# A change to a kernel

A Trainium2 kernel in raw Bass. Each change is traced through the code before it is run; then its result is given, and at the end why.

## The inputs

From the reference program:

~~~python
D_MODEL = 1024
BATCH = 1
SEQ = 1024
DEPTH = 1
N_MEM = 256
RWKV_HEAD = 64
RWKV_WIDTH = D_MODEL
RWKV_HEADS = RWKV_WIDTH // RWKV_HEAD
DECAY_LORA = 64
AAA_LORA = 64
VRES_LORA = 32
RWKV_GN_EPS = 64e-5
CONV_WIDTH = D_MODEL
CONV_KERNEL = 31
LN_EPS = 1e-5
MEM_HEADS = 4
MEM_WIDTH = D_MODEL
MEM_HEAD_DIM = MEM_WIDTH // MEM_HEADS
N_BRANCH = 3
RMS_EPS = 1e-6
SHIFT_SIZES = (RWKV_WIDTH, RWKV_WIDTH, RWKV_WIDTH, DECAY_LORA, AAA_LORA)
REST_SIZES = (RWKV_WIDTH, 2 * CONV_WIDTH, CONV_WIDTH, MEM_WIDTH, MEM_WIDTH, N_BRANCH * D_MODEL)
RWKV_SHIFT = sum(SHIFT_SIZES)
N_IN = RWKV_SHIFT + sum(REST_SIZES)
_first_inputs = first_inputs
_narrow_inputs = first_inputs
DEPTH_2 = 2
GLA_HEADS = 4
GLA_DK = 32
GLA_DV = 64
GLA_RANK = 16
GLA_GATE_TEMP = 16.0
DIFF_HEADS = 4
DIFF_HD = 64
DIFF_DV = 2 * DIFF_HD
HGRN_HEADS = 4
HGRN_DK = 64
HGRN_DV = 64
CHUNK = 16
Q_BLOCK = 128
ROPE_THETA = 10000.0
EPS = 1e-6
F_FLOOR = 1e-30
GLA_W = GLA_HEADS * GLA_DV
IN_W = sum(IN_SIZES)
def setup_inputs(seed=0):
    out = dict(first_inputs(seed))
    for name, value in second_inputs(seed + 1).items():
        if name != "x":
            out[name + "_2"] = value
    return out
def setup_inputs(seed=0):
    import zlib
    import numpy as np
    out = dict(_drawn_inputs(seed))
    spreads = {}
    factors = {'norm_pre_2': 2.986,
     'norm_post_2': 6.221,
     'gla_wa2_fwd_2': 7.369,
     'gla_ba_fwd_2': 8.0,
     'gla_wa2_bwd_2': 7.09,
     'gla_ba_bwd_2': 8.0,
     'gla_norm_2': 8.0,
     'diff_lq1_2': 8.0,
     'diff_lk1_2': 8.0,
     'diff_lq2_2': 6.663,
     'diff_lk2_2': 8.0,
     'diff_norm_2': 8.0,
     'hgrn_lb_logits_2': 7.618,
     'hgrn_norm_2': 8.0}
    for name, (base, spread) in spreads.items():
        noise = np.random.default_rng([zlib.crc32(name.encode()), seed]).standard_normal(out[name].shape)
        drawn = base * np.exp(spread * noise) if base else spread * noise
        out[name] = __import__('jax').numpy.asarray(drawn.astype(out[name].dtype))
    for name, factor in factors.items():
        out[name] = (out[name] * factor).astype(out[name].dtype)
    return out
~~~

## The kernel

This version passes the check below. Parts that the changes do not touch are left out, as marked.

~~~python
import itertools
import numpy as np
import concourse.bass as bass
from concourse import mybir
S = 1024
D = 1024
NMEM = 256
CB = 64
NCH = S // CB
NT = 8
C05 = float(np.exp(-0.5))
CONV_K = 31
VECS = {}
def vec_layout():
    at = 0
# ... lines 16 to 28 left out
C_ID, C_ONE, C_BLK, C_PERM = 1632, 1760, 1888, 2016
# ... lines 30 to 33 left out
        self.count, self.at, self.known = {}, {}, None
    def again(self):
        self.known, self.at, self.count = self.at, {}, {}
    def up(self, sem, name, key, by):
        if sem not in self.sems:
            self.sems[sem] = self.ctx.enter_context(self.nc.semaphore(sem))
        self.count[sem] = self.count.get(sem, 0) + by
        assert (name, key) not in self.at, (name, key)
        self.at[name, key] = self.sems[sem], self.count[sem]
        return self.at[name, key]
# ... lines 44 to 55 left out
    def wait_ge(self, sem, value):
        if value and self.most.get(id(sem), 0) < value:
            self.e.wait_ge(sem, value)
            self.most[id(sem)] = value
# ... lines 60 to 64 left out
    def up(self, name, *key):
        self.own = self.sig.up(f"{self.name}_{self.stage}", name, key, 1)
        return self.own[0], 1
# ... lines 68 to 72 left out
        self.order, self.slot, self.before, self.back = 0, {}, {}, {}
        self.kept = {}
    def take(self, use, size=1, among=None):
        lo, hi = among or (0, len(self.taken))
        kept = [j for u in self.kept.values() for j in u]
        first = min((i for i in range(lo, hi, size) if not any(j in kept for j in range(i, i + size))),
                    key=lambda i: max(o for o, _ in self.taken[i:i + size]))
        self.order += 1
        self.slot[use] = first
        self.before[use] = [u for _, u in self.taken[first:first + size] if u is not None]
        self.taken[first:first + size] = [(self.order, use)] * size
    def keep(self, use, size):
        self.kept[use] = range(self.slot[use], self.slot[use] + size)
    def leave(self, use):
        del self.kept[use]
    def give(self, use, *signals):
        self.back[use] = signals
    def free(self, use):
        return [s for u in dict.fromkeys(self.before[use]) for s in self.back.get(u, ())]
class Filler:
    def __init__(self, g):
        self.g, self.live, self.owed = g, True, 0.0
    def step(self, n=1.0):
        self.owed += n
        while self.owed >= 1 and self.live:
            self.owed -= 1
            try:
                next(self.g)
            except StopIteration:
                self.live = False
    def finish(self):
        while self.live:
            self.step()
def run(g):
    for _ in g:
        pass
def weave(main, *fillers):
    for stage in main:
        for f, *n in fillers:
            f.step(n[min(stage or 0, len(n) - 1)])
def build(nc, ctx, A, out):
# ... lines 114 to 118 left out
    MUL, ADD, SUB, MAX, MIN = ALU.mult, ALU.add, ALU.subtract, ALU.max, ALU.min
# ... lines 120 to 125 left out
    END1, END2 = CS1, CS1 + C_ID
    TMP = BOT
    arena = ctx.enter_context(nc.sbuf_tensor("arena", [128, TOP], f32))
# ... lines 129 to 133 left out
    def sl(o, n):
        return arena[:, o:o + n]
    def cols3(ap, a):
        return ap.rearrange("p (a b) -> p a b", a=a)
# ... lines 138 to 143 left out
    BA = cols3(sl(0, 8192), 8)
# ... lines 145 to 147 left out
    def V(name, i=0):
        c = VECS[name] + i
        return vec[:, c:c + 1]
    EPS6, EPSGN, EPSLN, L12 = (V("eps", i) for i in range(4))
    ident = cst[:, C_ID:C_ID + 128]
    ones = cst[:, C_ONE:C_ONE + 128]
    blk = cst[:, C_BLK:C_BLK + 128]
    perm = cst[:, C_PERM:C_PERM + 128]
# ... lines 156 to 169 left out
    ET = LB + 13312
# ... lines 171 to 174 left out
    small = ET + 12544
# ... lines 176 to 199 left out
    cos, sin = sl(T2, 1024), sl(T2 + 1024, 1024)
# ... lines 201 to 204 left out
    F0 = T2 + 3712
    masks = [maskf[:, 128 * i:128 * i + 128].bitcast(i32) for i in range(8)]
    XR = BC
    AT = sl(8192, 4096)
    V3 = cols3(sl(12288, 2048), 8)
    TT = [sl(14336, 512), sl(14848, 512)]
    qq = sl(15360, 1024)
    QF = [sl(17408, 1024), sl(16384, 1024)]
    KG = [sl(18432, 1024), sl(19456, 1024)]
# ... lines 214 to 224 stand in the diff
    sig = Signals(nc, ctx)
    at = sig.of
    ps = Slots(8)
    side_s, grid_s = Slots(2), Slots(4)
    def bank(use, n=512):
        i = ps.slot[use]
        return psum[:, 512 * i:512 * i + n]
    def pair(use):
        return bank(use, 1024)
    LOWER, UPPER = (0, 4), (4, 8)
    plan = []
    PROJ, DOT = {}, {}
    def do(*step):
        plan.append(step)
    def P(key, src, h, n=S, m=128, back=False, among=LOWER, deep=2):
        PROJ[key] = (src, h, n, m, back)
        steps = (n + 511) // 512 * 8 * (1 if h is None else 3)
        deep = deep if h is None else 3 * deep
        for part in range(steps // deep):
            yield
            if part == 0:
                do("load", key)
                ps.take(("proj", key), 2, among)
                ps.keep(("proj", key), 2)
            do("proj", key, part * deep, part * deep + deep)
        ps.leave(("proj", key))
    def one(step, use, among):
        ps.take(use, 1, among)
        do(*step)
    def two(step, use, among=LOWER):
        ps.take(use, 2, among)
        do(*step)
# ... lines 257 to 296 left out
        for lv in range(6):
# ... lines 298 to 368 left out
        for ct in range(NT):
# ... lines 370 to 384 left out
    def stat(tag, n, among=LOWER):
# ... lines 386 to 402 left out
    other = Filler(side())
# ... lines 404 to 408 left out
    for ct in range(NT + 1):
        states = Filler(chain(ct - 1) if ct else iter(()))
        ahead = live["ahead"] = Filler(early(ct + 1) if ct + 1 < NT else iter(()))
        if ct < NT:
            do("eye", ct)
        for _ in late(ct) if ct < NT else range(21):
# ... lines 415 to 432 left out
        for ct in range(NT):
# ... lines 434 to 458 left out
        for ct in range(8):
            yield from P(("km", ct), A["w_mem_kv"][ct], None, n=NMEM, among=UPPER)
            do("km", ct)
        for ct in range(8):
# ... lines 463 to 484 left out
    ahead = Filler(conv_norm())
    weave(merge(0, "w_proj_rwkv", None), (ahead, 0.5))
    ahead.finish()
    ahead = Filler(memory())
# ... lines 489 to 494 left out
        for ct in range(NT):
# ... lines 496 to 503 left out
        do("split", "y", k)
    closing("fin", A["w_out"], "y")
# ... lines 506 to 558 stand in the diff
                    one(("kt", L, t, d, g), ("kt", L, t, d, g), LOWER)
                yield
                one(("st", L, t, d), ("st", L, t, d), LOWER)
# ... lines 562 to 616 stand in the diff
        for k in range(8):
# ... lines 618 to 627 stand in the diff
        closing(f"post{L}", A["w_out_2"][L], f"m{L}")
        for ct in range(NT):
# ... lines 630 to 632 left out
    for stage, names in (
            ("weights", "load proj split"), ("stat", "stat_sq stat_add stat_sum stat_end norm_x norm_fin norm_pre close resid"),
            ("keys", "init shift lo_tanh ksq ksum kn kn2 lora_load lora lsig cs kh rkh bsum powers bon ar bk"),
            ("solve", "G eye prep vt ta sx sxe sp sq sqe bt"), ("chain", "decay w0 tu mr dd y0 ch ys"), ("groups", "gmean gsub gvar gnorm gaff gout"),
# ... lines 637 to 645 stand in the diff
    place_w, place_s, before_w, before_s = {}, {}, {}, {}
    free_w, free_s = [(i, None) for i in range(NST)], [(i, None) for i in range(NSP)]
# ... lines 648 to 676 left out
    def tensor_program(pe):
        def mm(o, l, r, start=True, stop=True):
            return pe.e.matmul(o, l, r, start=start, stop=stop)
        def tr(o, i, idn=None):
            return pe.e.matmul(o, i, ident if idn is None else idn, start=True, stop=True, is_transpose=True)
        def cleared(use):
            for s in ps.free(use):
                pe.wait_ge(*at(*s))
        def proj(key, first, last):
            if PROJ[key][1] is None:
                return plain(key, first, last)
            _, h, n, m, _ = PROJ[key]
# ... lines 689 to 709 left out
        def plain(key, first, last):
            _, _, n, m, back = PROJ[key]
# ... lines 712 to 740 left out
        def sums(use, name, mat, src):
            cleared(use)
            o = pair(use)
            mm(o[:, 0:512], mat, src[:, 0:512])
            mm(o[:, 512:1024], mat, src[:, 512:1024]).then_inc(*pe.up(name, *use))
# ... lines 746 to 937 left out
        def sv_turn(L, t, i):
# ... lines 939 to 943 left out
            x.then_inc(*pe.up("sv_turn", L, t, i))
        def ga_up(L, d):
            use = ("ga_up", L, d)
            cleared(use)
            pe.wait_ge(*at("ga", L))
            pe.wait_ge(*at("small_in", L))
            for c in (0, 512):
                x = mm(pair(use)[:, c:c + 512], wa2[0:32, 128 * d:128 * d + 128], ks[0:32, c:c + 512])
# ... lines 952 to 975 stand in the diff
                    pe.wait_ge(*at("qf_pool", L, t))
# ... lines 977 to 991 stand in the diff
            pe.wait_ge(*at("grow_dve", L, t, 6))
            pe.wait_ge(*at("grow_pool", L, t, 6))
            for c in range(4 * g, 4 * g + 4):
                x = tr(bank(use)[:, 128 * (c % 4):128 * (c % 4) + 128], KG[d][:, 128 * c:128 * c + 128])
            x.then_inc(*pe.up("kt", L, t, d, g))
        def st(L, t, d):
            nh, dk = heads(t)
# ... lines 999 to 1006 left out
        def so(L, t, p, c0):
            nh, dk = heads(t)
# ... lines 1009 to 1013 left out
            for c in range(c0, c0 + 2):
                cc = slice(128 * c, 128 * c + 128)
# ... lines 1016 to 1022 left out
            if c0 == 6:
                x.then_inc(*pe.up("so", L, t, p))
        def so_sum(L, t, p):
            pe.wait_ge(*at("so_sq", L, t, p))
            sums(("so_sum", L, t, p), "sums", blk, KG[p])
        def dv_turn(L, h):
            use = ("dv_turn", L, h)
# ... lines 1030 to 1041 stand in the diff
                for c in range(2):
# ... lines 1043 to 1049 stand in the diff
            use = ("dt", L, h, q, g)
            cleared(use)
            pe.wait_ge(*at("dw", L, h, q))
            for s in range(4):
                k = 4 * g + s
                x = tr(bank(use)[:, 128 * s:128 * s + 128], EX[q % 2][:, 128 * k:128 * k + 128])
            x.then_inc(*pe.up("dt", L, h, q, g))
        def dv(L, h, q):
            use = ("dv", L, h, q)
            cleared(use)
# ... lines 1060 to 1070 stand in the diff
                    dv_turn=dv_turn, rope=rope, qk=qk_, dt=dt, dv=dv, do_sum=do_sum)
        for name, *a in plan:
# ... lines 1073 to 1076 left out
    STAT = {
# ... lines 1078 to 1087 left out
    def stat_acc(tag):
        n, _, _, acc = STAT[tag]
# ... lines 1090 to 1112 left out
        L = int(tag[1])
# ... lines 1114 to 1128 left out
    def scalar_program(act):
        def f(o, i, func, bias=0.0, scale=1.0):
            return act.seq.activation(o, i, func, bias=bias, scale=scale)
# ... lines 1132 to 1146 left out
        def stat_sq(tag, k):
            n, src, bufs, _ = STAT[tag]
# ... lines 1149 to 1174 left out
        def stat_end(tag):
            n, _, _, rs = STAT[tag]
# ... lines 1177 to 1382 left out
        def small(L):
# ... lines 1384 to 1395 left out
        def sv_copy(L, t, i):
# ... lines 1397 to 1400 left out
        def sv_turn(L, t, i):
# ... lines 1402 to 1405 left out
        def sq_copy(L, t):
# ... lines 1407 to 1410 left out
        def sk_copy(L):
# ... lines 1412 to 1416 left out
        def ga_copy(L):
# ... lines 1418 to 1421 left out
        def ga_gate(L, d):
# ... lines 1423 to 1426 left out
            f(a, a, AF.Ln, bias=1.0).then_inc(*act.up("ga_ln", L, d))
            act.wait_ge(*at("ga_min", L, d))
            f(z, z, AF.Exp, scale=1.0 / 16).then_inc(*act.up("gate", L, 0, d))
        def hz_gate(L, t, d):
            p = ("proj", ("hz", L, t, d))
            act.wait_ge(*at(*p))
            f(KG[d], pair(p), AF.Sigmoid, scale=-1.0).then_inc(*act.up("hz_k", L, t, d))
            f(GG[d], pair(p), AF.Sigmoid).then_inc(*act.up("hz_g", L, t, d))
            ps.give(p, ("hz_g", L, t, d))
# ... lines 1436 to 1447 stand in the diff
            f(half(k, 1, m), half(KG[1], 1, m), AF.Copy).then_inc(*act.up("xk", L, t, lv))
# ... lines 1449 to 1455 stand in the diff
            return (qq, ks)[p] if t == 0 else BA[:, 5 + t, :]
        def so_copy(L, t, p):
            use = ("so", L, t, p)
            act.wait_ge(*at(*use))
            f(so_dst(t, p), pair(use), AF.Copy).then_inc(*act.up("so_copy", L, t, p))
            ps.give(use, ("so_copy", L, t, p))
            f(KG[p], so_dst(t, p), AF.Square).then_inc(*act.up("so_sq", L, t, p))
        def so_norm(L, t, p):
            use = ("so_sum", L, t, p)
            act.wait_ge(*at("sums", *use))
            f(KG[p], pair(use), AF.Ln, bias=EPS6, scale=1.0 / 64).then_inc(*act.up("so_ln", L, t, p))
            ps.give(use, ("so_ln", L, t, p))
            f(KG[p], KG[p], AF.Exp, scale=-0.5).then_inc(*act.up("so_rs", L, t, p))
        def sg_out(L, t, p):
            pr = ("proj", ("sg", L, t, p))
            act.wait_ge(*at(*pr))
            act.wait_ge(*at("so_norm", L, t, p))
            f(KG[p], pair(pr), AF.Sigmoid).then_inc(*act.up("sg_sig", L, t, p))
        def dv_copy(L, h):
# ... lines 1475 to 1513 stand in the diff
                act.wait_ge(*at("dv", L, h, q - 1))
            elif h:
                act.wait_ge(*at("dv", L, h - 1, 7))
            else:
# ... lines 1518 to 1548 stand in the diff
                act.stage = STAGE[name]
                does[name](*a)
    def last_spill(i):
        return [u for u in side_s.slot if side_s.slot[u] == i and u[0] not in ("glu", "gs")][-1]
    def vector_program(dve):
        def tt(o, a, b, op):
            return dve.seq.tensor_tensor(o, a, b, op)
        def stt(o, a, s, b, op0, op1):
            return dve.seq.scalar_tensor_tensor(o, a, s, b, op0, op1)
# ... lines 1558 to 1795 left out
        def norm_pre(L, k):
# ... lines 1797 to 1800 left out
        def small(L):
            lam_init = 0.8 - 0.6 * float(np.exp(-0.3 * L))
# ... lines 1803 to 1828 left out
        def ga_gate(L, d):
# ... lines 1830 to 1835 left out
        def hz_gate(L, t, d):
            hx = t - 1
# ... lines 1838 to 1841 left out
            ts(GG[d], GG[d], omlb, lbv, MUL, ADD).then_inc(*dve.up("hz_f", L, t, d))
            ts(GG[d], GG[d], 1e-30, None, MAX).then_inc(*dve.up("gate", L, t, d))
        def ks_(L, t):
            dve.wait_ge(*at("KG", L, t, 1))
            if t == 0:
                dve.wait_ge(*at("ga_up", L, 1))
# ... lines 1848 to 1876 stand in the diff
            tt(tree(0, lv + 1, True).unsqueeze(2), T[:, :, 0:1], T[:, :, 1:2], MUL).then_inc(*dve.up("grow_dve", L, t, lv))
        def st(L, t, d):
            use = ("st", L, t, d)
# ... lines 1880 to 1896 left out
        def so_norm(L, t, p):
            o = so_dst(t, p)
            dve.wait_ge(*at("so_rs", L, t, p))
            stt(o, o, V("gla_norm_2" if t == 0 else "hgrn_norm_2", L), KG[p], MUL, MUL).then_inc(*dve.up("so_norm", L, t, p))
        def sg_out(L, t, p):
# ... lines 1902 to 1905 left out
            tt(o, o, KG[p], MUL).then_inc(*dve.up("sg_out", L, t, p))
        def rope(L, h, i):
# ... lines 1908 to 1918 stand in the diff
            dve.seq.reduce_max(s[:, c:c + 1], pair(use), AX.X).then_inc(*dve.up("dmax0", L, h, q, c))
            ts(s[:, 2 + c:3 + c], s[:, c:c + 1], -0.125, None, MUL).then_inc(*dve.up("dmax", L, h, q, c))
        def dw(L, h, q):
            z = q % 2
            s = DST[:, 16 * z:16 * z + 16]
            dve.wait_ge(*at("dexp", L, h, q, 1))
            dve.seq.reciprocal(s[:, 6:8], s[:, 4:6]).then_inc(*dve.up("dw_rec", L, h, q))
            tt(s[:, 8:9], s[:, 7:8], sc[:, 4:5], MUL).then_inc(*dve.up("dw_lam", L, h, q))
            ts(EX[z], EX[z], s[:, 6:7], None, MUL).then_inc(*dve.up("dw0", L, h, q))
            stt(EX[z], EX[2], s[:, 8:9], EX[z], MUL, ADD).then_inc(*dve.up("dw", L, h, q))
# ... lines 1929 to 1942 stand in the diff
                dve.wait_ge(*at("xr_in", L))
                tt(BB[:, ct, :], BB[:, ct, :], STAT[f"post{L}"][3], MUL).then_inc(*dve.up("resid_mul_dve", L, ct))
                tt(XR[:, ct, :], XR[:, ct, :], BB[:, ct, :], ADD).then_inc(*dve.up("resid_dve", L, ct))
# ... lines 1946 to 1953 stand in the diff
                dve.stage = STAGE[name]
                does[name](*a)
    def pool_program(pool):
        def tt(o, a, b, op):
            return pool.seq.tensor_tensor(o, a, b, op)
        def init():
            pool.seq.memset(U[:, 0:32], 0.0).then_inc(*pool.up("U0pad"))
# ... lines 1961 to 2038 left out
        def qf(L, t):
            pool.wait_ge(*at("qq", L, t))
            pool.wait_ge(*at("gate", L, t, 1))
            tt(QF[1], qq, GG[1], MUL).then_inc(*pool.up("qf_pool", L, t))
# ... lines 2043 to 2058 stand in the diff
                pool.wait_ge(*at("xr_in", L))
                tt(BB[:, ct, :], BB[:, ct, :], STAT[f"post{L}"][3], MUL).then_inc(*pool.up("resid_mul_pool", L, ct))
                tt(XR[:, ct, :], XR[:, ct, :], BB[:, ct, :], ADD).then_inc(*pool.up("resid_pool", L, ct))
        does = dict(init=init, load=load, split=split, cs=cs, kh=kh, bk=bk, eye=eye, decay=decay, prep=prep, sx=sx, sxe=sxe, gnorm=gnorm, gaff=gaff, merge=merge,
                    uout=uout, qf=qf, grow=grow, rope=rope, resid=resid)
# ... lines 2064 to 2067 left out
    def tree(d, lv, new=False):
        a = (GG, TT)[lv % 2][d][:, 0:1024 >> lv]
        return a if new else a.rearrange("p (b two) -> p b two", two=2)
    def sync_program(sp):
# ... lines 2072 to 2076 left out
        def load(key):
            src, h, _, m, _ = PROJ[key]
# ... lines 2079 to 2114 left out
        def small_load(L):
            if L:
                sp.wait_ge(*at("ga_up", L - 1, 1))
                sp.wait_ge(*at("small", L - 1))
            sp.e.dma_start(wa2[0:32, :], A["wa2"][L]).then_inc(*sp.land("small_in", L, 0))
            sp.e.dma_start(lamv, A["lam"][L]).then_inc(*sp.land("small_in", L))
        def sg_out(L, t, p):
            if t == 0:
# ... lines 2123 to 2129 stand in the diff
        def xr_load(L):
            sp.wait_ge(*at("sg_out", L, 2, 0))
            sp.wait_ge(*at("dg_out", L, 3))
            sp.wait_ge(*at("dv", L, 3, 7))
# ... lines 2134 to 2158 left out
    with nc.Block() as block:
        @block.tensor
        def _(e):
            tensor_program(Queue(e, sig, "pe"))
        @block.scalar
        def _(e):
            scalar_program(Queue(e, sig, "act"))
        @block.vector
        def _(e):
            vector_program(Queue(e, sig, "dve"))
        @block.gpsimd
        def _(e):
            pool_program(Queue(e, sig, "pool"))
        @block.sync
        def _(e):
            sync_program(Queue(e, sig, "sp"))
def constants():
# ... lines 2176 to 2192 left out
    cos, sin = np.cos(ang).astype(np.float32), np.sin(ang).astype(np.float32)
    c2 = np.concatenate([np.concatenate([cos] * 4, 0), np.concatenate([-sin, sin, -sin, sin], 0)], 1)
    mk = np.zeros((128, 1024), np.int32)
# ... lines 2196 to 2207 left out
def kernel(**inputs):
# ... lines 2209 to 2211 left out
    I = {k: np.asarray(v) for k, v in inputs.items()}
# ... lines 2213 to 2215 left out
    c1, c2, mk = constants()
# ... lines 2217 to 2237 left out
        "w_in_2": np.stack([tiles(np.concatenate([w2[i][:, 0:768], w2[i][:, 800:]], 1)) for i in range(2)]),
# ... lines 2239 to 2243 left out
    A, feed = {}, {}
    for name, a in arrays.items():
        a = np.ascontiguousarray(a)
        feed[f"in_{name}"] = a
        A[name] = nc.dram_tensor(f"in_{name}", a.shape, mybir.dt.from_np(a.dtype), kind="ExternalInput").ap()
# ... lines 2249 to 2254 left out
~~~

## The check

Each version is built for the chip and then run in the instruction-level simulator with its race detector on. The run must end, and the outputs must be finite and agree with the reference within bounds. A version can fail by a data race, a semaphore race, a deadlock, NaN or inf, wrong values, a read of memory that it has not written, or a refusal by the build. The simulator fills memory that was never written with NaN and refuses most reads of bytes that still belong to an earlier tile.

## Change 1, to the kernel above

~~~diff
--- before.py
+++ after.py
@@ -214,11 +214,12 @@
     GG = [sl(20480, 1024), sl(21504, 1024)]
     ks = sl(22528, 1024)
     WT = sl(23552, 1024)
-    qk = [sl(0, 1024), sl(1024, 1024)]
     EX = [sl(F0 + 1024 * i, 1024) for i in range(3)]
-    VD = cols3(sl(F0 + 3072, 1024), 8)
+    VD = [cols3(sl(F0 + 3072, 1024), 8), cols3(sl(F0 + 4160, 1024), 8)]
     DST = sl(F0 + 4096, 64)
-    assert F0 + 4160 <= END2
+    PX = sl(F0 + 5184, 1024)
+    QK = [[sl(0, 1024), sl(1024, 1024)], [sl(F0 + 6208, 1024), sl(F0 + 7232, 1024)]]
+    assert F0 + 8256 <= END2
     KINDS = ("o", "cu", "cg", "mg", "q", "g0", "g1", "g2")
     scr = {k: nc.dram_tensor(f"scr_{k}", (8, 128, 1024), f32, kind="Internal").ap() for k in KINDS + ("x",)}
     scr_mix = nc.dram_tensor("scr_mix", (2, 128, 1024), f32, kind="Internal").ap()
@@ -506,53 +507,56 @@
     for ct in range(NT):
         do("norm_fin", ct)
     do("consts2")
+    def held(step, use):
+        ps.take(use, 2, LOWER)
+        ps.keep(use, 2)
+        do(*step)
     def scan(L):
         w = A["w_in_2"][L]
         for t in range(3):
             gla, hx = t == 0, max(t - 1, 0)
             nh = 4 if gla else 2
             for i, ct in enumerate((2, 3) if gla else (28 + hx,)):
-                yield from P(("sv", L, t, i), w[ct], f"p{L}")
+                yield from P(("sv", L, t, i), w[ct], f"p{L}", deep=4)
                 do("sv_copy", L, t, i)
                 yield
                 two(("sv_turn", L, t, i), ("sv_turn", L, t, i))
-            yield from P(("sq", L, t), w[0 if gla else 22 + hx], f"p{L}")
+            yield from P(("sq", L, t), w[0 if gla else 22 + hx], f"p{L}", deep=4)
             do("sq_copy", L, t)
             if gla:
-                yield from P(("sk", L), w[1], f"p{L}")
+                yield from P(("sk", L), w[1], f"p{L}", deep=4)
                 do("sk_copy", L)
-                yield from P(("ga", L), A["w_ga"][L], f"p{L}", m=32)
+                yield from P(("ga", L), A["w_ga"][L], f"p{L}", m=32, deep=4)
                 do("ga_copy", L)
                 for d in range(2):
+                    yield
                     two(("ga_up", L, d), ("ga_up", L, d))
                     yield
                     do("ga_gate", L, d)
-                    yield
             else:
                 for d in range(2):
-                    yield from P(("hz", L, t, d), w[24 + 2 * d + hx], f"p{L}")
+                    yield from P(("hz", L, t, d), w[24 + 2 * d + hx], f"p{L}", deep=4)
                     do("hz_gate", L, t, d)
             do("ks", L, t)
-            for g in range(2):
-                for h in range(nh):
-                    ps.take(("diag", L, t, g, h), 1, LOWER)
-                do("diag", L, t, g)
+            yield
+            parts = [(g, p) for g in range(2) for p in range(nh // 2)]
+            for g, p in parts:
+                held(("diag", L, t, g, p), ("diag", L, t, g, p))
                 yield
+                do("diage", L, t, g, p)
+                ps.leave(("diag", L, t, g, p))
             do("qf", L, t)
+            yield
             for lv in range(7):
                 do("xk", L, t, lv)
-                for g in range(2):
-                    for h in range(nh):
-                        ps.take(("lev", L, t, lv, g, h), 1, LOWER)
-                    do("lev", L, t, lv, g, 0)
+                yield
+                for g, p in parts:
+                    held(("lev", L, t, lv, g, p), ("lev", L, t, lv, g, p))
                     yield
-                    do("lev", L, t, lv, g, 1)
-                    do("leve", L, t, lv, g)
-                    if g == 0:
-                        yield
-                do("grow", L, t, lv)
-                yield
-                yield
+                    if (g, p) == parts[-1]:
+                        do("grow", L, t, lv)
+                    do("leve", L, t, lv, g, p)
+                    ps.leave(("lev", L, t, lv, g, p))
                 yield
             for d in range(2):
                 for g in range(2):
@@ -562,55 +566,88 @@
                 yield
             for p in range(nh // 2):
                 ps.take(("so", L, t, p), 2, LOWER)
+                ps.keep(("so", L, t, p), 2)
                 for c in range(0, 8, 2):
                     do("so", L, t, p, c)
                     yield
                 do("so_copy", L, t, p)
+                ps.leave(("so", L, t, p))
                 yield
-                two(("so_sum", L, t, p), ("so_sum", L, t, p))
+                held(("so_sum", L, t, p), ("so_sum", L, t, p))
+                yield
                 do("so_norm", L, t, p)
-                yield from P(("sg", L, t, p), w[4 + p if gla else 30 + hx], f"p{L}")
+                ps.leave(("so_sum", L, t, p))
+                yield from P(("sg", L, t, p), w[4 + p if gla else 30 + hx], f"p{L}", deep=4)
                 do("sg_out", L, t, p)
-    def diff(L):
-        w = A["w_in_2"][L]
-        def scores(h, q):
+    def dv_ready(L, h):
+        yield from P(("dvp", L, h), A["w_in_2"][L][14 + h], f"p{L}", deep=4)
+        do("dv_copy", L, h)
+        yield
+        two(("dv_turn", L, h), ("dv_turn", L, h))
+    def qk_ready(L, h):
+        for i in range(2):
+            yield from P(("dqk", L, h, i), A["w_in_2"][L][6 + 4 * i + h], f"p{L}", deep=4)
+            do("dq_copy", L, h, i)
+            yield
+            two(("rope", L, h, i), ("rope", L, h, i))
+            yield
+    def head_out(L, h):
+        do("do_sq", L, h)
+        yield
+        two(("do_sum", L, h), ("do_sum", L, h))
+        do("do_norm", L, h)
+        yield from P(("dg", L, h), A["w_in_2"][L][18 + h], f"p{L}", deep=4)
+        do("dg_out", L, h)
+        yield
+    def beside(L, h):
+        if h < 3:
+            yield from dv_ready(L, h + 1)
+        if h:
+            yield from head_out(L, h - 1)
+        if h < 3:
+            yield from qk_ready(L, h + 1)
+    def attend(L, n):
+        (h, q), last = divmod(n, 8), divmod(n - 1, 8)
+        if n < 32:
             for c in range(2):
                 ps.take(("ds", L, h, q, c), 2, UPPER)
             do("qk", L, h, q)
-            do("ds", L, h, q, 0)
+            for c in range(2):
+                do("dmax", L, h, q, c)
             yield
-            do("ds", L, h, q, 1)
+            for c in range(2):
+                do("dexp", L, h, q, c)
+            yield
+        if n:
+            for g in range(2):
+                one(("dt", L, *last, g), ("dt", L, *last, g), UPPER)
+        if n < 32:
             do("dw", L, h, q)
+        yield
+        if n:
+            for g in range(2):
+                do("WT", L, *last, g)
+        yield
+        if n:
+            one(("dv", L, *last), ("dv", L, *last), UPPER)
             yield
-        def values(h, q):
-            for g in range(2):
-                one(("dt", L, h, q, g), ("dt", L, h, q, g), UPPER)
-                yield
-            one(("dv", L, h, q), ("dv", L, h, q), UPPER)
-            yield
-        for h in range(4):
-            yield from P(("dvp", L, h), w[14 + h], f"p{L}", among=UPPER)
-            do("dv_copy", L, h)
-            yield
-            two(("dv_turn", L, h), ("dv_turn", L, h), UPPER)
-            for i in range(2):
-                yield from P(("dqk", L, h, i), w[6 + 4 * i + h], f"p{L}", among=UPPER)
-                do("dq_copy", L, h, i)
-                yield
-                two(("rope", L, h, i), ("rope", L, h, i), UPPER)
-            yield
-            yield
-            for q in range(8):
-                yield from scores(h, q)
-                if q:
-                    yield from values(h, q - 1)
-            yield from values(h, 7)
-            do("do_sq", L, h)
-            yield
-            two(("do_sum", L, h), ("do_sum", L, h), UPPER)
-            do("do_norm", L, h)
-            yield from P(("dg", L, h), w[18 + h], f"p{L}", among=UPPER)
-            do("dg_out", L, h)
+            do("do", L, *last)
+    def mix(L):
+        ahead = Filler(scan(L))
+        for g in (dv_ready(L, 0), qk_ready(L, 0)):
+            weave(g, (ahead, 1.2))
+        for n in range(33):
+            if n % 8 == 0 and n < 32:
+                other = Filler(beside(L, n // 8))
+            for _ in attend(L, n):
+                ahead.step(0.6)
+                other.step(0.64)
+                ahead.step(0.6)
+            if n % 8 == 7:
+                other.finish()
+        do("mix_load", L)
+        weave(head_out(L, 3), (ahead, 2.0))
+        ahead.finish()
     for L in range(2):
         do("small_load", L)
         run(stat(f"pre{L}", S))
@@ -618,10 +655,7 @@
             do("norm_pre", L, k)
             do("split", f"p{L}", k)
         do("small", L)
-        ahead = Filler(scan(L))
-        weave(diff(L), (ahead, 1.0))
-        ahead.finish()
-        do("mix_load", L)
+        mix(L)
         do("xr_load", L)
         for k in range(8):
             do("split", f"m{L}", k)
@@ -637,9 +671,9 @@
             ("side", "glu_s glu spill tap"), ("merge", "back_o back_u fetch merge uadd usum umean uvar usqs urs uout"),
             ("memory", "mem_load mem_norm km vmp vm q_load ms mt matt"),
             ("small", "x_load consts2 small_load small mix_load xr_load store"),
-            ("scan", "sv_copy sv_turn sq_copy sk_copy ga_copy ga_up ga_gate hz_gate ks diag qf xk lev leve grow kt st so"
+            ("scan", "sv_copy sv_turn sq_copy sk_copy ga_copy ga_up ga_gate hz_gate ks diag diage qf xk lev leve grow kt st so"
                      " so_copy so_sum so_norm sg_out"),
-            ("diff", "dv_copy dv_turn dq_copy rope qk ds dw dt dv do_sq do_sum do_norm dg_out")):
+            ("diff", "dv_copy dv_turn dq_copy rope qk dmax dexp dw dt WT dv do do_sq do_sum do_norm dg_out")):
         for name in names.split():
             STAGE[name] = stage
     order = [s[1] for s in plan if s[0] == "load"]
@@ -952,24 +986,25 @@
             x.then_inc(*pe.up("ga_up", L, d))
         def heads(t):
             return (4, 32) if t == 0 else (2, 64)
-        def diag(L, t, g):
+        def head(use, x):
+            return cols3(pair(use)[:, 512 * x:512 * x + 512], 4)
+        def diag(L, t, g, p):
             nh, dk = heads(t)
-            for h in range(nh):
-                cleared(("diag", L, t, g, h))
+            use = ("diag", L, t, g, p)
+            cleared(use)
             pe.wait_ge(*at("ks", L, t))
             pe.wait_ge(*at("qq", L, t))
             for c in range(4 * g, 4 * g + 4):
                 cc = slice(128 * c, 128 * c + 128)
-                for h in range(nh):
-                    r = slice(dk * h, dk * h + dk)
-                    x = mm(bank(("diag", L, t, g, h))[:, 128 * (c % 4):128 * (c % 4) + 128], ks[r, cc], qq[r, cc])
-            x.then_inc(*pe.up("diag", L, t, g))
-        def lev(L, t, lv, g, x2):
+                for j in range(2):
+                    r = slice(dk * (2 * p + j), dk * (2 * p + j) + dk)
+                    x = mm(head(use, j)[:, c % 4, :], ks[r, cc], qq[r, cc])
+            x.then_inc(*pe.up(*use))
+        def lev(L, t, lv, g, p):
             nh, dk = heads(t)
-            m = 1 << lv
-            if x2 == 0:
-                for h in range(nh):
-                    cleared(("lev", L, t, lv, g, h))
+            m, use = 1 << lv, ("lev", L, t, lv, g, p)
+            cleared(use)
+            if (g, p) == (0, 0):
                 pe.wait_ge(*at("xk", L, t, lv))
                 if lv == 0:
                     pe.wait_ge(*at("qf_dve", L, t))
@@ -977,15 +1012,14 @@
                 else:
                     pe.wait_ge(*at("grow_dve", L, t, lv - 1))
                     pe.wait_ge(*at("grow_pool", L, t, lv - 1))
-            for c in range(4 * g + 2 * x2, 4 * g + 2 * x2 + 2):
+            for c in range(4 * g, 4 * g + 4):
                 cc = slice(128 * c, 128 * c + 128)
-                for h in range(nh):
-                    r = slice(dk * h, dk * h + dk)
+                for j in range(2):
+                    r = slice(dk * (2 * p + j), dk * (2 * p + j) + dk)
                     q = QF[1][r, cc]
                     qv = bass.AP(q.tensor, q.offset, [list(q.ap[0]), [2 * m, 64 // m], [1024 + m, 2], [1, m]])
-                    x = mm(bank(("lev", L, t, lv, g, h))[:, 128 * (c % 4):128 * (c % 4) + 128], (ks, qq)[lv % 2][r, cc], qv)
-            if x2 == 1:
-                x.then_inc(*pe.up("lev", L, t, lv, g))
+                    x = mm(head(use, j)[:, c % 4, :], (ks, qq)[lv % 2][r, cc], qv)
+            x.then_inc(*pe.up(*use))
         def kt(L, t, d, g):
             use = ("kt", L, t, d, g)
             cleared(use)
@@ -1030,12 +1064,12 @@
             cleared(use)
             pe.wait_ge(*at("dv_copy", L, h))
             for j in range(8):
-                x = tr(pair(use)[:, 128 * j:128 * j + 128], EX[0][:, 128 * j:128 * j + 128])
+                x = tr(pair(use)[:, 128 * j:128 * j + 128], PX[:, 128 * j:128 * j + 128])
             x.then_inc(*pe.up("dv_turn", L, h))
         def rope(L, h, i):
             use = ("rope", L, h, i)
             pe.wait_ge(*at("dq_copy", L, h, i))
-            sums(use, "rope", perm, EX[0])
+            sums(use, "rope", perm, PX)
         def qk_(L, h, q):
             pe.wait_ge(*at("rope_add", L, h, 1))
             for o in (0, 512):
@@ -1043,7 +1077,7 @@
                     use, r = ("ds", L, h, q, c), slice(64 * c, 64 * c + 64)
                     if o == 0:
                         cleared(use)
-                    x = mm(pair(use)[:, o:o + 512], qk[0][r, 128 * q:128 * q + 128], qk[1][r, o:o + 512])
+                    x = mm(pair(use)[:, o:o + 512], QK[h % 2][0][r, 128 * q:128 * q + 128], QK[h % 2][1][r, o:o + 512])
                     if o:
                         x.then_inc(*pe.up("ds", *use[1:]))
         def dt(L, h, q, g):
@@ -1060,11 +1094,11 @@
             pe.wait_ge(*at("WT", L, h, q, 1))
             pe.wait_ge(*at("VD", L, h))
             for k in range(8):
-                x = mm(bank(use)[:, 0:128], VD[:, k, :], WT[:, 128 * k:128 * k + 128], k == 0, k == 7)
+                x = mm(bank(use)[:, 0:128], VD[h % 2][:, k, :], WT[:, 128 * k:128 * k + 128], k == 0, k == 7)
             x.then_inc(*pe.up("dv", L, h, q))
         def do_sum(L, h):
             pe.wait_ge(*at("do_sq", L, h))
-            sums(("do_sum", L, h), "sums", ones, EX[0])
+            sums(("do_sum", L, h), "sums", ones, PX)
         does = dict(proj=proj, vmp=vmp, stat_sum=stat_sum, ksum=ksum, lora=lora, bsum=bsum, G=g_mats, vt=vt, sx=sx, sp=sp,
                     sq=sq, ta=ta, bt=bt, w0=w0, tu=tu, mr=mr, dd=dd, y0=y0, ch=ch_step, ys=ys, gmean=gmean, gvar=gvar, usum=usum, usqs=usqs, ms=ms, mt=mt,
                     matt=matt, sv_turn=sv_turn, ga_up=ga_up, diag=diag, lev=lev, kt=kt, st=st, so=so, so_sum=so_sum,
@@ -1436,12 +1470,12 @@
         def xk(L, t, lv):
             k, m = (ks, qq)[lv % 2], 1 << lv
             if lv == 0:
-                act.wait_ge(*at("diag", L, t, 1))
+                act.wait_ge(*at("diag", L, t, 1, 1 if t == 0 else 0))
                 act.wait_ge(*at("qf_dve", L, t))
                 act.wait_ge(*at("qf_pool", L, t))
             else:
                 if lv > 1:
-                    act.wait_ge(*at("lev", L, t, lv - 2, 1))
+                    act.wait_ge(*at("lev", L, t, lv - 2, 1, 1 if t == 0 else 0))
                 act.wait_ge(*at("grow_dve", L, t, lv - 1))
                 act.wait_ge(*at("grow_pool", L, t, lv - 1))
             f(half(k, 0, m), half(KG[0], 0, m), AF.Copy).then_inc(*act.up("xk0", L, t, lv))
@@ -1449,7 +1483,7 @@
         def kt(L, t, d, g):
             use = ("kt", L, t, d, g)
             act.wait_ge(*at(*use))
-            act.wait_ge(*at("lev", L, t, 6, 1))
+            act.wait_ge(*at("lev", L, t, 6, 1, 1 if t == 0 else 0))
             f(cols3((qq, ks)[d], 8)[:, 4 * g:4 * g + 4, :], cols3(bank(use), 4), AF.Copy).then_inc(*act.up("kt_copy", L, t, d, g))
             ps.give(use, ("kt_copy", L, t, d, g))
         def so_dst(t, p):
@@ -1475,39 +1509,46 @@
             p = ("proj", ("dvp", L, h))
             act.wait_ge(*at(*p))
             if h:
-                act.wait_ge(*at("dg_out", L, h - 1))
+                act.wait_ge(*at("rope_add", L, h - 1, 1))
             else:
                 act.wait_ge(*at("small", L))
-            f(EX[0], pair(p), AF.Copy).then_inc(*act.up("dv_copy", L, h))
+            f(PX, pair(p), AF.Copy).then_inc(*act.up("dv_copy", L, h))
             ps.give(p, ("dv_copy", L, h))
         def dv_turn(L, h):
             use = ("dv_turn", L, h)
             act.wait_ge(*at(*use))
-            if h:
-                act.wait_ge(*at("dv", L, h - 1, 7))
-            f(VD, cols3(pair(use), 8), AF.Copy).then_inc(*act.up("VD", L, h))
+            if h > 1:
+                act.wait_ge(*at("dv", L, h - 2, 7))
+            f(VD[h % 2], cols3(pair(use), 8), AF.Copy).then_inc(*act.up("VD", L, h))
             ps.give(use, ("VD", L, h))
         def dq_copy(L, h, i):
             p = ("proj", ("dqk", L, h, i))
             act.wait_ge(*at(*p))
             if i:
-                act.wait_ge(*at("rope", "rope", L, h, 0))
-                act.wait_ge(*at("rope_cos", L, h, 0))
-            f(EX[0], pair(p), AF.Copy).then_inc(*act.up("dq_copy", L, h, i))
+                act.wait_ge(*at("rope_add", L, h, 0))
+            elif h < 2:
+                act.wait_ge(*at("dv_turn", L, h))
+            else:
+                act.wait_ge(*at("dg_out", L, h - 2))
+            f(PX, pair(p), AF.Copy).then_inc(*act.up("dq_copy", L, h, i))
             ps.give(p, ("dq_copy", L, h, i))
-        def ds(L, h, q, c):
+        def dexp(L, h, q, c):
             use, z = ("ds", L, h, q, c), q % 2
             s = DST[:, 16 * z:16 * z + 16]
             act.wait_ge(*at("dmax", L, h, q, c))
             if c == 0:
                 if q > 1:
                     act.wait_ge(*at("dt", L, h, q - 2, 1))
+                elif h:
+                    act.wait_ge(*at("dt", L, h - 1, q + 6, 1))
             elif q:
                 act.wait_ge(*at("dw", L, h, q - 1))
+            elif h:
+                act.wait_ge(*at("dw", L, h - 1, 7))
             act.seq.activation(EX[z] if c == 0 else EX[2], pair(use), AF.Exp, bias=s[:, 2 + c:3 + c], scale=0.125,
                                accum_out=s[:, 4 + c:5 + c]).then_inc(*act.up("dexp", L, h, q, c))
             ps.give(use, ("dexp", L, h, q, c))
-        def dt(L, h, q, g):
+        def WT_(L, h, q, g):
             use = ("dt", L, h, q, g)
             act.wait_ge(*at(*use))
             if q:
@@ -1518,31 +1559,36 @@
                 act.wait_ge(*at("x_out", L, 7))
             f(WT[:, 512 * g:512 * g + 512], bank(use), AF.Copy).then_inc(*act.up("WT", L, h, q, g))
             ps.give(use, ("WT", L, h, q, g))
-        def dv(L, h, q):
+        def do_(L, h, q):
             use = ("dv", L, h, q)
             act.wait_ge(*at(*use))
             f(BA[:, 2 + h, 128 * q:128 * q + 128], bank(use)[:, 0:128], AF.Copy).then_inc(*act.up("do", L, h, q))
             ps.give(use, ("do", L, h, q))
         def do_sq(L, h):
-            act.wait_ge(*at("dt", L, h, 6, 1))
-            f(EX[0], BA[:, 2 + h, :], AF.Square).then_inc(*act.up("do_sq", L, h))
+            if h < 2:
+                act.wait_ge(*at("dv_turn", L, h + 2))
+            elif h == 2:
+                act.wait_ge(*at("rope_add", L, 3, 1))
+            else:
+                act.wait_ge(*at("dg_out", L, 2))
+            f(PX, BA[:, 2 + h, :], AF.Square).then_inc(*act.up("do_sq", L, h))
         def do_norm(L, h):
             use = ("do_sum", L, h)
             act.wait_ge(*at("sums", *use))
-            f(EX[0], pair(use), AF.Ln, bias=EPS6, scale=1.0 / 128).then_inc(*act.up("do_ln", L, h))
+            f(PX, pair(use), AF.Ln, bias=EPS6, scale=1.0 / 128).then_inc(*act.up("do_ln", L, h))
             ps.give(use, ("do_ln", L, h))
-            f(EX[0], EX[0], AF.Exp, scale=-0.5).then_inc(*act.up("do_rs", L, h))
+            f(PX, PX, AF.Exp, scale=-0.5).then_inc(*act.up("do_rs", L, h))
         def dg_out(L, h):
             p = ("proj", ("dg", L, h))
             act.wait_ge(*at(*p))
             act.wait_ge(*at("do_norm", L, h))
-            f(EX[0], pair(p), AF.Sigmoid).then_inc(*act.up("dg_sig", L, h))
+            f(PX, pair(p), AF.Sigmoid).then_inc(*act.up("dg_sig", L, h))
         does = dict(load=load, split=split, stat_sq=stat_sq, stat_end=stat_end, shift=shift, lo_tanh=lo_tanh, ksq=ksq, kn=kn,
                     lsig=lsig, cs=cs, powers=powers, vt=vt, ta=ta, bt=bt, w0=w0, tu=tu, dd=dd, y0=y0, gsub=gsub, gnorm=gnorm, gaff=gaff, gout=gout, glu_s=glu_s,
                     spill=spill, tap=tap, back_o=back_o, back_u=back_u, uvar=uvar, urs=urs, uout=uout, km=km, vm=vm, ms=ms,
                     mt=mt, close=close, small=small, sv_copy=sv_copy, sv_turn=sv_turn, sq_copy=sq_copy, sk_copy=sk_copy,
                     ga_copy=ga_copy, ga_gate=ga_gate, hz_gate=hz_gate, xk=xk, kt=kt, so_copy=so_copy, so_norm=so_norm,
-                    sg_out=sg_out, dv_copy=dv_copy, dv_turn=dv_turn, dq_copy=dq_copy, ds=ds, dt=dt, dv=dv, do_sq=do_sq,
+                    sg_out=sg_out, dv_copy=dv_copy, dv_turn=dv_turn, dq_copy=dq_copy, dexp=dexp, WT=WT_, do=do_, do_sq=do_sq,
                     do_norm=do_norm, dg_out=dg_out)
         for name, *a in plan:
             if name in does:
@@ -1848,29 +1894,30 @@
             tt(ks, KG[0], KG[1], ADD).then_inc(*dve.up("ks", L, t))
         def heads(t):
             return 4 if t == 0 else 2
-        def diag(L, t, g):
-            dve.wait_ge(*at("diag", L, t, g))
-            for h in range(heads(t)):
-                use = ("diag", L, t, g, h)
-                o = AT[:, 1024 * h + 512 * g:1024 * h + 512 * g + 512]
-                tt(cols3(o, 4), cols3(bank(use), 4), ident.unsqueeze(1).to_broadcast([128, 4, 128]), MUL).then_inc(*dve.up("AT0", *use))
-                ps.give(use, ("AT0", *use))
+        def diage(L, t, g, p):
+            use = ("diag", L, t, g, p)
+            dve.wait_ge(*at(*use))
+            for j in range(2):
+                o = AT[:, 1024 * (2 * p + j) + 512 * g:1024 * (2 * p + j) + 512 * g + 512]
+                tt(cols3(o, 4), cols3(pair(use)[:, 512 * j:512 * j + 512], 4), ident.unsqueeze(1).to_broadcast([128, 4, 128]),
+                   MUL).then_inc(*dve.up("AT0", *use, j))
+            ps.give(use, ("AT0", *use, 1))
         def qf(L, t):
             dve.wait_ge(*at("qq", L, t))
             dve.wait_ge(*at("gate", L, t, 0))
             tt(QF[0], qq, GG[0], MUL).then_inc(*dve.up("qf_dve", L, t))
-        def leve(L, t, lv, g):
-            dve.wait_ge(*at("lev", L, t, lv, g))
+        def leve(L, t, lv, g, p):
+            use = ("lev", L, t, lv, g, p)
+            dve.wait_ge(*at(*use))
             dve.wait_ge(*at("consts2"))
             mk = masks[lv + 1].unsqueeze(1).to_broadcast([128, 4, 128])
-            for h in range(heads(t)):
-                use = ("lev", L, t, lv, g, h)
-                o = AT[:, 1024 * h + 512 * g:1024 * h + 512 * g + 512]
-                dve.seq.copy_predicated(cols3(o, 4), mk, cols3(bank(use), 4)).then_inc(*dve.up("ATl", *use))
-                ps.give(use, ("ATl", *use))
+            for j in range(2):
+                o = AT[:, 1024 * (2 * p + j) + 512 * g:1024 * (2 * p + j) + 512 * g + 512]
+                dve.seq.copy_predicated(cols3(o, 4), mk, cols3(pair(use)[:, 512 * j:512 * j + 512], 4)).then_inc(*dve.up("ATl", *use, j))
+            ps.give(use, ("ATl", *use, 1))
         def grow(L, t, lv):
             dve.wait_ge(*at("xk", L, t, lv))
-            dve.wait_ge(*at("lev", L, t, lv, 1))
+            dve.wait_ge(*at("lev", L, t, lv, 1, 1 if t == 0 else 0))
             m, T = 1 << lv, tree(0, lv)
             tt(half(KG[0], 0, m), half(KG[0], 0, m), T[:, :, 1:2].to_broadcast([128, 512 >> lv, m]), MUL).then_inc(*dve.up("grow_k", L, t, lv))
             tt(half(QF[0], 1, m), half(QF[0], 1, m), T[:, :, 0:1].to_broadcast([128, 512 >> lv, m]), MUL).then_inc(*dve.up("grow_q", L, t, lv))
@@ -1908,11 +1955,12 @@
             use = ("rope", L, h, i)
             dve.wait_ge(*at("rope", *use))
             dve.wait_ge(*at("consts2"))
-            tt(EX[1], pair(use), sin, MUL).then_inc(*dve.up("rope_sin", L, h, i))
+            dve.wait_ge(*at("rope_cos", L, h, i))
+            tt(PX, pair(use), sin, MUL).then_inc(*dve.up("rope_sin", L, h, i))
             ps.give(use, ("rope_sin", L, h, i))
-            dve.wait_ge(*at("rope_cos", L, h, i))
-            tt(qk[i], qk[i], EX[1], ADD).then_inc(*dve.up("rope_add", L, h, i))
-        def ds(L, h, q, c):
+            x = QK[h % 2][i]
+            tt(x, x, PX, ADD).then_inc(*dve.up("rope_add", L, h, i))
+        def dmax(L, h, q, c):
             use, z = ("ds", L, h, q, c), q % 2
             s = DST[:, 16 * z:16 * z + 16]
             dve.wait_ge(*at(*use))
@@ -1929,14 +1977,14 @@
         def do_norm(L, h):
             o = BA[:, 2 + h, :]
             dve.wait_ge(*at("do_rs", L, h))
-            stt(o, o, V("diff_norm_2", L), EX[0], MUL, MUL).then_inc(*dve.up("do_norm", L, h))
+            stt(o, o, V("diff_norm_2", L), PX, MUL, MUL).then_inc(*dve.up("do_norm", L, h))
         def dg_out(L, h):
             lam_init = 0.8 - 0.6 * float(np.exp(-0.3 * L))
             o, p = BA[:, 2 + h, :], ("proj", ("dg", L, h))
             dve.wait_ge(*at("dg_sig", L, h))
-            stt(EX[0], pair(p), 1.0 - lam_init, EX[0], MUL, MUL).then_inc(*dve.up("dg_silu", L, h))
+            stt(PX, pair(p), 1.0 - lam_init, PX, MUL, MUL).then_inc(*dve.up("dg_silu", L, h))
             ps.give(p, ("dg_silu", L, h))
-            tt(o, o, EX[0], MUL).then_inc(*dve.up("dg_out", L, h))
+            tt(o, o, PX, MUL).then_inc(*dve.up("dg_out", L, h))
         def resid(L, ct):
             if ct % 2 == 0:
                 dve.wait_ge(*at("stat", f"post{L}"))
@@ -1946,8 +1994,8 @@
         does = dict(stat_add=stat_add, init=init, norm_x=norm_x, split=split, shift=shift, kn=kn, kn2=kn2, rkh=rkh, cs=cs, kh=kh, bon=bon, ar=ar, bk=bk, G=g_mats,
                     sxe=sxe, sqe=sqe, mr=mr, ch=ch_step, ys=ys, gsub=gsub, gout=gout, glu=glu, spill=spill, tap=tap, merge=merge,
                     uadd=uadd, uvar=uvar, umean=umean, uout=uout, mem_norm=mem_norm, ms=ms, matt=matt, close=close, norm_fin=norm_fin,
-                    norm_pre=norm_pre, small=small, ga_gate=ga_gate, hz_gate=hz_gate, ks=ks_, diag=diag, qf=qf, leve=leve,
-                    grow=grow, st=st, so_norm=so_norm, sg_out=sg_out, rope=rope, ds=ds, dw=dw, do_norm=do_norm,
+                    norm_pre=norm_pre, small=small, ga_gate=ga_gate, hz_gate=hz_gate, ks=ks_, diage=diage, qf=qf, leve=leve,
+                    grow=grow, st=st, so_norm=so_norm, sg_out=sg_out, rope=rope, dmax=dmax, dw=dw, do_norm=do_norm,
                     dg_out=dg_out, resid=resid)
         for name, *a in plan:
             if name in does:
@@ -2043,16 +2091,16 @@
         def grow(L, t, lv):
             m, T = 1 << lv, tree(1, lv)
             pool.wait_ge(*at("xk", L, t, lv))
-            pool.wait_ge(*at("lev", L, t, lv, 1))
+            pool.wait_ge(*at("lev", L, t, lv, 1, 1 if t == 0 else 0))
             tt(half(KG[1], 1, m), half(KG[1], 1, m), T[:, :, 0:1].to_broadcast([128, 512 >> lv, m]), MUL).then_inc(*pool.up("grow_k1", L, t, lv))
             tt(half(QF[1], 0, m), half(QF[1], 0, m), T[:, :, 1:2].to_broadcast([128, 512 >> lv, m]), MUL).then_inc(*pool.up("grow_q1", L, t, lv))
             tt(tree(1, lv + 1, True).unsqueeze(2), T[:, :, 0:1], T[:, :, 1:2], MUL).then_inc(*pool.up("grow_pool", L, t, lv))
         def rope(L, h, i):
             pool.wait_ge(*at("dq_copy", L, h, i))
             pool.wait_ge(*at("consts2"))
-            if h:
-                pool.wait_ge(*at("ds", L, h - 1, 7, 1))
-            tt(qk[i], EX[0], cos, MUL).then_inc(*pool.up("rope_cos", L, h, i))
+            if h > 1:
+                pool.wait_ge(*at("ds", L, h - 2, 7, 1))
+            tt(QK[h % 2][i], PX, cos, MUL).then_inc(*pool.up("rope_cos", L, h, i))
         def resid(L, ct):
             if ct % 2:
                 pool.wait_ge(*at("stat", f"post{L}"))
@@ -2123,7 +2171,7 @@
                 sp.wait_ge(*at("sg_out", L, t, p))
                 sp.e.dma_start(scr_mix[p], (qq, ks)[p]).then_inc(*sp.land("mix_out", L, p))
         def mix_load(L):
-            sp.wait_ge(*at("ds", L, 3, 7, 1))
+            sp.wait_ge(*at("ds", L, 2, 7, 1))
             sp.wait_ge(*at("mix_out", L, 1))
             for k in range(2):
                 sp.e.dma_start(BA[:, k, :], scr_mix[k]).then_inc(*(sp.land("mix_in", L) if k else sp.land("mix_in", L, 0)))
~~~

### Trace

**1. Hunks in order.**
- Buffers: `VD` becomes two 1024-column tiles, `PX` is new, and `QK` is two pairs. The assert moves to `F0 + 8256`.
- `held` is added: take two banks in LOWER and keep them.
- `scan`: `deep=4`. `diag` and `lev` are recut by head pair `(g, p)`, with `diage` split off.
- `diff` becomes `dv_ready`, `qk_ready`, `head_out`, `beside`, `attend` and `mix`. Projections move to LOWER; scores, `dt` and `dv` stay in UPPER.
- `mix_load` is emitted before `head_out(L, 3)`. STAGE gains names.
- TensorE: `diag` and `lev` keys; `PX`, `QK`, `VD[h % 2]`.
- ScalarE: `dexp`, `WT_`, `do_` and new `PX` waits.
- VectorE: `diage`, `leve`, `rope`, `dmax`.
- Pool and SP: keys, `h - 2` waits, and `ds(L, 2, 7, 1)`.

**2. Columns.** From F0: EX 0–3071, VD[0] 3072–4095, DST 4096–4159, VD[1] 4160–5183, PX 5184–6207, QK[1] 6208–8255. These are disjoint and end at 8256, as asserted. The values of T2 and CS1 are left out, so the assert and any earlier tenant of 4160–8255 cannot be checked. The first PX write waits on `at("small", L)`. VD[1] and QK[1] are first written further down that chain.

**3. PX, one buffer shared by all.** Does every writer follow the last reader? By plan order:
- `dv_copy(0)` is read by `dv_turn(0)`. `dq_copy(0,0)` waits on `dv_turn(0)`.
- VectorE `rope` overwrites PX with the sine product. It waits on the TensorE sums and now on `rope_cos` before that write, which covers both readers.
- `dq_copy(0,1)` waits on `rope_add(0,0)`.
- `dv_copy(1)` waits on `rope_add(0,1)`; `dq_copy(1,0)` waits on `dv_turn(1)`.
- In `beside(1)`, `dv_copy(2)` waits on `rope_add(1,1)` and `do_sq(0)` on `dv_turn(2)`. Then `do_norm` waits on its sums, the sigmoid on `do_norm`, and `dq_copy(2,0)` on `dg_out(0)`.
- `beside(2)` repeats this: `dv_copy(3)` on `rope_add(2,1)`, `do_sq(1)` on `dv_turn(3)`, `dq_copy(3,0)` on `dg_out(1)`.
- `do_sq(2)` waits on `rope_add(3,1)` and `do_sq(3)` on `dg_out(2)`.

Each wait names the immediately preceding use in `beside`'s order.

**4. Does `do_sq(0)` run before head 0 is complete?** `beside(1)` starts at n=8, while `do(0,7)` is emitted after the last of `attend(8)`'s five yields. Five steps of 0.64 give three filler steps. A 48-matmul projection at depth 12 takes four yields and `dv_copy` a fifth, so `do_sq` comes with the sixth, in `attend(9)`. The same step emits `dv_turn(2)`, whose ScalarE half waits on `dv(0,7)`, already in the plan from `attend(8)`. The same count serves heads 1 and 2: `beside(3)` skips `dv_ready`, so its `do_sq(2)` needs a separate look.

**5. `beside(3)`.** With h=3, `head_out(L, 2)` runs at the first filler step of n=24, since nothing precedes it. The accumulator reaches 0.64 at the first yield and 1.28 at the second, so `do_sq(2)` enters the plan after `dexp` of n=24. But `dv(2,7)` and `do(2,7)` are emitted at the end of `attend(24)`, after `last = (2, 7)` has passed dt, WT and dv. What orders them? `do_sq(2)` waits only on `rope_add(L, 3, 1)`, emitted by n=23. So in ScalarE's own order, `f(PX, BA[:, 2 + h, :], AF.Square)` for h=2 precedes `f(BA[:, 2 + h, 128 * q:128 * q + 128], ...)` for q=7. Plan order is ScalarE's issue order, so no semaphore can reverse it.

**6. Consequence.** Columns 896–1023 of BA row 4 are squared before head 2's last block lands. For L=0 they hold what BA had there earlier; the row is a view of `sl(0, 8192)`, used by earlier phases, so the bytes are probably old finite values. `do_sum` adds the squares over partitions, so RMS scales for 128 of head 2's 1024 positions come from stale data. Can the later steps also outrun `do(2,7)`? Filler credit after `attend(24)`'s five yields is 3.2, so three steps:
- the first emits `do_sq(2)`;
- the second emits `do_sum`, `do_norm` and the first projection yield;
- the third emits projection work.

VectorE `do_norm` multiplies `o` (the whole BA row 4) by PX in place. The ScalarE half of `do_norm(2)` precedes `do(2,7)` in issue, but the VectorE half has no wait on `do(2,7)`, and `do(2,7)` has none on `do_norm(2)`.

**7. Check of the filler timing.** Per yield of `attend`, `other.step(0.64)` is called once: owed is 0.64, then 1.28 (first `next`), 0.92, 1.56 (second), 1.20 (third). `other` is a new Filler at n=24, so the credit starts at 0. The first `next` runs at yield 2, after `dexp`; the second at yield 4, after `WT`; the third at yield 5, after `dv` was emitted; `do` comes after that. The order in step 5 therefore holds, and `do_norm(2)` is planned before `do(2,7)`.

**8. Race or wrong values?** `do(2,7)` waits on `dv(2,7)` and writes BA row 4, columns 896–1023. VectorE `do_norm(2)` waits on `do_rs(2)` and reads and writes the same columns. After `do_rs`, ScalarE goes on to `do(2,7)`. On VectorE, `do_norm(2)` follows `dw(3,0)`. The wait chain of `do(2,7)` is `dv(2,7)` → `WT(2,7,·)` → `dt` → `dw(2,7)`. None of these passes through `do_norm(2)`. TensorE issues `dv(2,7)` after `do_sum(2)`, and the bank clear on `dv` needs only `dexp`. So nothing orders the two writes: a write-write and read-write overlap between engines.

**9. Other places.** Two generators share LOWER's two pairs, each keeping at most one, so `take` always finds a pair. `ga_up` is unkept over one yield, but the least-recent rule gives the other stream the other pair. In UPPER, `ds` fills four banks, `dt` reuses pair 0 after `dexp(c=0)`, and `dv` pair 1. EX[z] is protected by `dt` of two blocks back and EX[2] by `dw`. QK[h%2] is protected by `ds(h - 2, 7, 1)`. `mix_load` writes only rows 0 and 1 (QK[0]), last read by head 2, and about 215 scan steps have run by then, past t=0's roughly 105.

**10. Keys.** Every printed `diag` and `lev` wait in `xk`, `kt` and `grow` has the new last index: 1 for t=0 and 0 otherwise, matching `nh // 2` parts. Lines 1009–1013 and 1016–1022 of `so` are left out.

**11. Weighing.** The fault is head 2's: `beside(3)` lacks the `dv_ready` that delays `head_out` for heads 0 and 1. The stale square is certain by plan order. The unordered overlap on BA row 4 is met during the run, at `do(2,7)` against `do_norm(2)`, before any output is compared. The forecast is a race report, with wrong values behind it.

Verdict before the run: it fails with a data race (chance of passing: 6 in 100).

### Result

The version failed with a data race.

~~~text
RaceCondition: Single-core race (core 0)
WRITE(arena) without proper synchronization with prior op WRITE(arena) which is DVE instruction #1521, but this WRITE is only synchronized with DVE instructions through #1516.
Prior Instruction I-30485 : DVE TensorScalarPtr wait:S[dve_diff]>=222 out=[dt.float32@arena_set+4096:[[40128, 128], [1, 1024]]] in=[dt.float32@arena_set+4096:[[40128, 128], [1, 1024]], dt.float32@arena_set+38043:[[40128, 128], [1, 1]], dt.float32@arena_set+33472:[[40128, 128], [1, 1024]]] op0=AluOpType.mult reverse0=False op1=AluOpType.mult reverse1=False apply_transpose=False is_tensor_scalar_addr=False is_scalar_tensor_tensor=True is_tensor_tensor_scan=False negate_second_output=False  update:S[dve_diff]++1
Current Instruction I-25025 : ACT Activation wait:S[act_weights]>=175 out=[dt.float32@arena_set+4992:[[40128, 128], [1, 128]]] in=[dt.float32@psum_set+3072:[[4096, 128], [1, 128]], 0, 1, 0] func=ActivationFunctionType.Copy  update:S[act_diff]++1
  Fil
~~~

## Trying a fix

Steps 5 to 8 found this: prior DVE #1521 is `do_norm(2)` over columns 4096–5119, the current ACT copy from `psum_set+3072` is `do(2,7)` at 4992, synchronized only through #1516. `beside(3)` must delay `head_out(L, 2)` past `attend(24)`; a wait cannot reverse ScalarE's order.

~~~diff
--- before.py
+++ after.py
@@ -603,4 +603,7 @@
         if h < 3:
             yield from dv_ready(L, h + 1)
+        else:
+            for _ in range(5):
+                yield
         if h:
             yield from head_out(L, h - 1)
~~~

Five empty steps put `do_sq(2)` on the sixth filler step, in `attend(25)`, as for heads 0 and 1; `attend(24)` grants three. `do(2,7)` then precedes `do_rs(2)` on ScalarE, whose count VectorE awaits. The remaining `head_out` steps fit before `other.finish()` at n=31, so `do_sq(3)` still follows `dg_out(2)`. The risk is a fault later in the run, in the left-out tenants of the new columns or in layer 1; it looks smaller than the cure. Chance of passing: 83 in 100.

The patched version passed the check.

The patched version passed the simulator's check; it was not run on a chip. The patch cures the fault: `do_sq(2)` and `do_norm(2)` are now planned after `do(2,7)`. Three empty steps would have sufficed, so two are margin. The order rests on a yield count, so a change to the 0.64 credit would need a recount.

## Why change 1 failed

ScalarE's issue order is plan order, so a producer on ScalarE has to be planned before its reader there; `do_rs` then carries that order to VectorE. Before the change, `diff` ran `values(h, 7)` ahead of `do_sq`, and that protected the row.

A chip would compute from stale data (not run): the Trainium skill's PSUM page makes ScalarE's queue strict FIFO, so the square reads 128 columns before they are written, on every schedule.

The trace in hindsight. The trace's forecast was right: a data race was reported. Steps 5, 7 and 8 decided it. The stale square of step 6 goes with the same repair in the patched version, since both follow from the early `head_out`.

One false count, in step 9: "t=0's roughly 105" recounts to 98 scan yields, which leaves its conclusion standing. Step 4 also misspoke: "The same count serves heads 1 and 2" holds for head 1 only, since `do_sq(2)` comes from `beside(3)`, as the rest of that sentence and step 5 say. Step 6's "probably old finite values" was a guess. Step 2 rested on left-out values of T2 and CS1; the build went through, so the space assert held.

To carry over. When work moves into a filler paced by fractional credits, count the yields for each trip, above all one whose first part is skipped by a condition, and check that no step is planned before a producer that it reads on the same in-order queue: the delay had kept that order, and no wait can restore it there. Across queues, check that a wait orders the two.
